# A change to a kernel

A Trainium2 kernel in Tile. Each change is traced through the code before it is run; then its result is given, and at the end why.

## The inputs

From the reference program:

~~~python
D_MODEL = 1024
BATCH = 1
SEQ = 256
DEPTH = 1
D_MIX = D_MODEL
D_CONV = D_MIX // 2
CONV_GROUPS = 8
D_GLA = D_MIX - D_CONV
GLA_HEADS = 4
HEAD_V = D_GLA // GLA_HEADS
HEAD_K = HEAD_V // 2
D_GLA_K = GLA_HEADS * HEAD_K
GATE_RANK = 16
GATE_NORMALIZER = 16.0
CHUNK = 64
D_FF = 2816
CONV_WIDTH = 3
EPS = 1e-6
SPLIT_SIZES = (D_CONV, D_CONV, D_CONV,
               D_GLA_K, D_GLA_K, D_GLA, D_GLA,
               GATE_RANK, GATE_RANK)
D_IN = sum(SPLIT_SIZES)
QBLK = 128
P_DIM = 256
MLA_HEADS = 8
Q_LORA = 256
KV_LORA = 128
NOPE_D = 64
ROPE_D = 32
V_D = 64
ROPE_THETA = 10000.0
ML_HEADS = 4
ML_HD = 128
ML_W = ML_HEADS * ML_HD
CONV_K = 4
MIX_W = MLA_HEADS * V_D + ML_W
IN_W = Q_LORA + KV_LORA + ROPE_D + ML_W + ML_W + ML_HEADS + ML_HEADS
N_GROUPS = 4
EXPERTS_PER_GROUP = 8
N_EXPERTS = N_GROUPS * EXPERTS_PER_GROUP
TOP_K = 2
D_EXPERT = 256
MOE_BLK = 128
_drawn_inputs = setup_inputs
def setup_inputs(seed=0):
    out = dict(first_inputs(seed))
    for name, value in second_inputs(seed + 1).items():
        if name != "x":
            out[name + "_2"] = value
    return out
def setup_inputs(seed=0):
    import zlib
    import numpy as np
    out = dict(_drawn_inputs(seed))
    spreads = {}
    factors = {'gate_bias_fwd': 2.871,
     'gate_bias_bwd': 2.804,
     'q_norm_g_2': 8.0,
     'kv_norm_g_2': 7.984,
     'conv_b_2': 3.882,
     'b_igate_2': 64.0,
     'mh_norm_g_2': 13.791,
     'ml_skip_2': 24.863,
     'b_router_group_2': 64.0,
     'b_router_expert_2': 42.057,
     'norm_ple_g_2': 64.0,
     'norm_ffn_g_2': 6.189}
    for name, (base, spread) in spreads.items():
        noise = np.random.default_rng([zlib.crc32(name.encode()), seed]).standard_normal(out[name].shape)
        drawn = base * np.exp(spread * noise) if base else spread * noise
        out[name] = jnp.asarray(drawn.astype(out[name].dtype))
    for name, factor in factors.items():
        out[name] = (out[name] * factor).astype(out[name].dtype)
    return out
~~~

## The kernel

This version passes the check below. Parts that the changes do not touch are left out, as marked.

~~~python
import itertools
import math
from contextlib import ExitStack
import numpy as np
import concourse.bass as bass
import concourse.tile as tile
from concourse import mybir
FT = mybir.dt.float32
FR = mybir.dt.float32r
BF = mybir.dt.bfloat16
I32 = mybir.dt.int32
U32 = mybir.dt.uint32
AF = mybir.ActivationFunctionType
OP = mybir.AluOpType
AX = mybir.AxisListType
PSUM = bass.MemoryType.PSUM
T = 256
D = 1024
KT = 8
FF = 22
EPS = 1e-6
QUADS = (4, 6, 8, 10, 12, 14)
BLOCKS = [(4, 6), (0, 1), (2, 3), (8, 10), (12, 14)]
BUSY = (3, 3)
UNITS = [g for b in BLOCKS for g in b]
SPARE = 6
AFTER = UNITS[UNITS.index(SPARE) + 1]
COLS = {}
def _col_layout():
    at = 0
    for name, n in (("g_mix", 8), ("g_mix_post", 8), ("g_ffn", 8), ("g_ffn_post", 8), ("conv_a", 12),
                    ("gate_bias", 4), ("head_norm", 1), ("conv_ffn", 132), ("g_mix2", 8), ("g_q", 2),
                    ("g_kv", 1), ("conv_w", 16), ("conv_b", 4), ("mh_norm", 4), ("ml_skip", 4),
                    ("g_moe", 8), ("g_ple", 8), ("gate_if", 2), ("rope", 4)):
        COLS[name] = (at, n)
        at += n
    return at
NCOL = _col_layout()
WARM = 10
class Act:
    SETS = {AF.Exp: "natural_log_exp_and_others", AF.Ln: "natural_log_exp_and_others", AF.Silu: "silu_and_others",
            AF.Tanh: "silu_and_others", AF.Sin: "silu_and_others"}
    def __init__(self, tc):
        self.tc, self.eng = tc, tc.nc.scalar
        self.dma_start = self.eng.dma_start
        self.now, self.users, self.load, self.block = None, [], None, None
    def order(self, later, earlier):
        self.tc.add_manual_dep(later, earlier.name, mybir.DependencyInfo(mybir.DependencyClass.NoSync,
                                                                         mybir.DependencyReason.DATA), reason="table set")
    def table(self, name):
        b = self.tc.nc.cur_bb
        if b is not self.block:
            self.block, self.users, self.load = b, [], None
        if name != self.now:
            ld = self.eng.preload_act_table_set(name).ins
            for u in self.users:
                self.order(ld, u)
            self.now, self.users, self.load = name, [], ld
    def activation(self, out, in_, func, **kw):
        name = self.SETS.get(func)
        if name:
            self.table(name)
        i = self.eng.activation(out, in_, func, **kw)
        if name:
            if self.load is not None:
                self.order(i.ins, self.load)
            self.users.append(i.ins)
        return i
class Kern:
    def __init__(self, ctx, tc, I, out, dump=None):
        self.ctx, self.tc, self.I, self.out, self.dump = ctx, tc, I, out, dump
        self.keep = None
        self.nc = tc.nc
        self.V, self.A, self.PE, self.SP, self.G = self.nc.vector, Act(tc), self.nc.tensor, self.nc.sync, self.nc.gpsimd
    def col(self, name, i=0, rows=slice(None)):
        at, n = COLS[name]
        return self.cols[rows, at + i:at + i + 1]
    def split(self, hl, src, scale=None, eng=None):
        h, l = hl if isinstance(hl, tuple) else (hl[:, 0], hl[:, 1])
        if scale is None:
            a = self.A.activation(h, src, AF.Copy)
            v = (eng or self.V).tensor_tensor(l, src, h.bitcast(FT), op=OP.subtract)
        else:
            a = self.A.activation(h, src, AF.Copy, scale=scale)
            v = self.V.scalar_tensor_tensor(l, src, scale, h.bitcast(FT), op0=OP.mult, op1=OP.subtract)
        return a, v
    def two(self, name, shape):
        return [self.lp.tile(shape, FR, name=name, tag=f"hlA{i}") for i in range(2)]
    def mm3(self, ps, wH, wL, xH, xL, first, last):
        self.mm(ps, wH, xH, first, False)
        self.mm(ps, wH, xL, False, False)
        self.mm(ps, wL, xH, False, last)
    def mm(self, ps, lhsT, rhs, first=True, last=True):
        return self.kept(self.PE.matmul(ps, lhsT, rhs, start=first, stop=last, skip_group_check=True))
    def warm(self, n, ps=None):
        ps = ps or self.bank()
        for _ in range(n):
            self.mm(ps, self.onb, self.onb[:, None].to_broadcast([128, 4, 128]))
        return ps
    def kept(self, i):
        if self.keep:
            if self.keep is not True:
                self.A.order(i.ins, self.keep.ins)
            self.keep = i
        return i
    def rsqrt(self, out, src):
        self.A.activation(out, src, AF.Ln, bias=self.epsc[:, 0:1])
        self.A.activation(out, out, AF.Exp, scale=-0.5)
    def acc(self, name="acc"):
        return self.pp.tile([128, 512], FT, name=name, tag="acc", bufs=4)
    def bank(self, name="mm"):
        return self.pp.tile([128, 512], FT, name=name, tag="mm", bufs=4)
    def stream_init(self, raw, hl):
        self.raw_bufs, self.hl_bufs = raw, hl
        self.pages, self.where = [], []
        self.n_load = self.n_prep = self.n_take = 0
        self.raw_t, self.hl_t, self.raw_loads = {}, {}, []
        for _ in range(3):
            self.wring.tile([128, 2, 1024], FR, name="hl", tag="hl", bufs=hl)
    def stream_add(self, dram, n_units):
        for u in range(n_units):
            if u % 2 == 0:
                self.pages.append((dram[u // 2], min(2, n_units - u)))
            self.where.append((len(self.pages) - 1, u % 2))
    def _load(self):
        j = self.n_load
        if j < len(self.pages):
            src, n = self.pages[j]
            t = self.raws.tile([128, 2048], FT, name="raw", tag="raw", bufs=self.raw_bufs)
            if j:
                self.raw_loads.append(self.SP.dma_start(t[:, 0:n * 1024], src[:, 0:n * 1024]))
            else:
                self.first_page = [(t[:, a:b], src[:, a:b]) for a, b in ((0, 512), (512, 1024), (1024, 2048))]
            self.raw_t[j] = t
            self.n_load += 1
    def _prep(self, eng=None):
        u = self.n_prep
        pg, i = self.where[u]
        while pg not in self.raw_t:
            self._load()
        hl = self.wring.tile([128, 2, 1024], FR, name="hl", tag="hl", bufs=self.hl_bufs)
        for a in (0, 512) if u == 0 else (0,):
            b = 512 if u == 0 else 1024
            self.prepared = self.split(hl[:, :, a:a + b], self.raw_t[pg][:, i * 1024 + a:i * 1024 + a + b], eng=eng)
        self.hl_t[u] = hl
        self.n_prep += 1
        if i == self.pages[pg][1] - 1:
            del self.raw_t[pg]
            while self.n_load < min(len(self.pages), pg + 1 + self.raw_bufs):
                self._load()
    def take(self):
        u = self.n_take
        while self.n_prep <= u:
            self._prep()
        self.n_take += 1
        return self.hl_t.pop(u)
    def pump(self, after=(), most=4, eng=None, ahead=3):
        for _ in range(min(most, self.n_take + ahead - self.n_prep, len(self.where) - self.n_prep)):
            self._prep(eng)
            self.keep_after(self.prepared, after)
    def keep_after(self, later, earlier):
        for a, b in zip(later, earlier):
            self.A.order(a.ins, b.ins)
    def strips(self, extra=None, bank=None):
        bank = bank or self.bank
        ps = [bank(), bank()]
        for j in range(4):
            w = self.take().rearrange("p a (k n) -> p a k n", k=2)
            for k in range(2):
                kt = 2 * j + k
                if extra:
                    extra(kt)
                passes = (0, self.xH), (1, self.xH), (0, self.xL)
                if self.n_take <= 2:
                    passes = passes[0], passes[2], passes[1]
                for i, (wh, x) in enumerate(passes):
                    for s in range(4):
                        self.last_mm = self.mm(ps[s // 2][:, (s % 2) * T:(s % 2 + 1) * T],
                                               w[:, wh, k, s * 128:(s + 1) * 128], x[:, kt],
                                               kt + i == 0 and s % 2 == 0, kt + i == KT + 1)
            self.pump()
        return [p.rearrange("p (a t) -> p a t", a=2) for p in ps]
    def rows_product(self, acc, hls, acts, first, last):
        for b in range(4):
            for i, (hl, a) in enumerate(zip(hls, acts)):
                for s in range(2):
                    ms = slice((2 * b + s) * 128, (2 * b + s + 1) * 128)
                    self.mm3(acc[b][:, s * T:(s + 1) * T], hl[:, 0, ms], hl[:, 1, ms], a[:, 0], a[:, 1],
                             first and i == 0 and s == 0, last and i == len(hls) - 1)
    def run(self):
        tc, ctx = self.tc, self.ctx
        self.const = ctx.enter_context(tc.tile_pool(name="const", bufs=1))
        self.pp = ctx.enter_context(tc.tile_pool(name="psum", bufs=1, space=PSUM))
        dram = ctx.enter_context(tc.tile_pool(name="dram", bufs=1, space=bass.MemoryType.DRAM))
        self.pl_dram = dram.tile([128, 2 * D], FT, name="pl_dram")
        self.raws = ctx.enter_context(tc.tile_pool(name="raws", bufs=1, side="right", reuse_waits="tile"))
        self.wring_cm = tc.tile_pool(name="wring", bufs=1, side="right")
        self.wring = self.wring_cm.__enter__()
        self.stream_init(3, 4)
        self.stream_add(self.I["w1"], 100)
        self.stream_add(self.I["w2"], 15)
        self.stream_add(self.I["w_o"], 8)
        self.lp = ctx.enter_context(tc.tile_pool(name="long", bufs=1, reuse_waits="tile"))
        with tc.tile_pool(name="b1", bufs=1) as self.b1:
            bm_cm = tc.tile_pool(name="bm", bufs=1)
            self.bm = bm_cm.__enter__()
            self.mixer(bm_cm)
            if self.dump != "x1":
                self.feed_forward()
        if self.dump in ("x1", "x2"):
            if self.dump == "x2":
                self.b2c_cm.__exit__(None, None, None)
            self.wring_cm.__exit__(None, None, None)
            return
        self.block2()
    def consts(self):
        V, G, c = self.V, self.G, self.const
        jp = self.bm.tile([128, 128], I32, name="jp")
        G.iota(jp, pattern=[[1, 128]], base=0, channel_multiplier=-1)
        self.ident = c.tile([128, 128], FT, name="ident")
        V.tensor_scalar(self.ident, jp, 0, None, op0=OP.is_equal)
        self.ident1 = self.bm.tile([128, 128], FT, name="ident1")
        V.tensor_scalar(self.ident1, self.ident, 1.0, None, op0=OP.add)
        self.upper = self.bm.tile([128, 128], I32, name="upper")
        V.tensor_scalar(self.upper, jp, 0, None, op0=OP.is_gt)
        self.upb = c.tile([128, 128], BF, name="upb")
        V.tensor_scalar(self.upb, jp, 0, None, op0=OP.is_gt)
        G.memset(self.onesh, 1.0 / 128)
    def mixer(self, bm_cm):
        V, A, G, PE, SP = self.V, self.A, self.G, self.PE, self.SP
        I, b1, c, bm = self.I, self.b1, self.const, self.bm
        mm, mm3, col = self.mm, self.mm3, self.col
        self.cols = c.tile([128, NCOL], FT, name="cols")
        xT = self.xT = c.tile([128, KT, T], FT, name="xT", tag="c8")
        self.onb = c.tile([128, 128], BF, name="onb")
        V.memset(self.onb, 1.0)
        self.keep = True
        self.warm(WARM)
        self.keep = None
        lr_raw = bm.tile([128, KT, 32], FT, name="lr_raw")
        gup = bm.tile([128, 512], FT, name="gup")
        SP.dma_start(xT[:, 0:2], I["xT"][:, 0:2])
        A.dma_start(self.cols, I["cols"])
        self._load()
        SP.dma_start(*self.first_page[0])
        SP.dma_start(lr_raw, I["w_lr"])
        SP.dma_start(*self.first_page[1])
        for j in range(1, 4):
            if j == 2:
                SP.dma_start(*self.first_page[2])
            SP.dma_start(xT[:, 2 * j:2 * j + 2], I["xT"][:, 2 * j:2 * j + 2])
        self._load()
        self._load()
        ones = c.tile([128, 2, 128], FT, name="ones", tag="ones")
        self.onesD, self.onesh = ones[:, 0], ones[:, 1]
        G.memset(self.onesD, 1.0 / D)
        self.epsc = c.tile([128, 2], FT, name="epsc")
        G.memset(self.epsc[:, 0:1], EPS)
        G.memset(self.epsc[:, 1:2], 1.0)
        xHL = self.two("xHL", [128, KT, T])
        sq = b1.tile([128, KT, T], FT, name="sq", tag="w8", bufs=3)
        lrw = bm.tile([128, 2, KT, 32], FR, name="lrw")
        self.split(lrw, lr_raw)
        for kt in range(KT):
            self.split((xHL[0][:, kt], xHL[1][:, kt]), xT[:, kt], col("g_mix", kt))
            if kt == 1:
                self._prep()
            if kt == 3:
                self._prep()
        V.memset(gup, 0.0)
        SP.dma_start(gup[0:32], I["gate_up"])
        for kt in range(0, KT, 2):
            A.activation(sq[:, kt:kt + 2], xT[:, kt:kt + 2], AF.Square)
        self.fold(sq)
        self.consts()
        xH, xL = self.xH, self.xL = xHL
        rb = bm.tile([128, T], FT, name="rb")
        rb2 = bm.tile([128, T], FT, name="rb2")
        rb_b2 = rb[:, None, :].to_broadcast([128, 2, T])
        rb2_b2 = rb2[:, None, :].to_broadcast([128, 2, T])
        lrT = bm.tile([128, T], FT, name="lrT")
        V.memset(lrT, 0.0)
        p_lr = self.acc()
        def lr(kt):
            if kt == 6:
                self.norm_factor(rb)
            mm3(p_lr[0:32, 0:T], lrw[:, 0, kt], lrw[:, 1, kt], xH[:, kt], xL[:, kt], kt == 0, kt == KT - 1)
        pq, pk = self.strips(lr)
        V.tensor_tensor(lrT[0:32], p_lr[0:32, 0:T], rb[0:32], op=OP.mult)
        ppre = [self.acc(), self.acc()]
        for s in range(4):
            mm(ppre[s // 2][:, (s % 2) * T:(s % 2 + 1) * T], gup[:, s * 128:(s + 1) * 128], lrT)
        q = bm.tile([128, 2, T], FT, name="q")
        k = bm.tile([128, 2, T], FT, name="k")
        V.scalar_tensor_tensor(q, pq, 0.125, rb_b2, op0=OP.mult, op1=OP.mult)
        V.tensor_tensor(k, pk, rb_b2, op=OP.mult)
        V.tensor_tensor(rb2, rb, rb, op=OP.mult)
        mn = bm.tile([128, 4, T], FT, name="mn", tag="g4", bufs=6)
        e = bm.tile([128, 4, T], FT, name="e", tag="g4", bufs=6)
        cum = bm.tile([128, 4, 2, 128], FT, name="cum", tag="g4", bufs=6)
        cm = bm.tile([128, 4, 2, 128], FT, name="cm", tag="g4", bufs=6)
        ep = bm.tile([128, 4, T], FT, name="ep", tag="g4", bufs=6)
        en = bm.tile([128, 4, T], FT, name="en", tag="g4", bufs=6)
        fac = bm.tile([128, 4], FT, name="fac")
        qd = bm.tile([128, 2, 2, T], FT, name="qd", tag="m4", bufs=5)
        kd = bm.tile([128, 2, 2, T], FT, name="kd", tag="m4", bufs=5)
        for s in range(4):
            src = ppre[s // 2][:, (s % 2) * T:(s % 2 + 1) * T]
            A.activation(e[:, s], src, AF.Abs, bias=col("gate_bias", s))
            V.tensor_scalar(mn[:, s], src, col("gate_bias", s), 0.0, op0=OP.add, op1=OP.min)
        A.activation(e, e, AF.Exp, scale=-1.0)
        A.activation(e, e, AF.Ln, bias=self.epsc[:, 1:2])
        for s in range(4):
            for h in range(2):
                o_, m_, e_ = cum[:, s, h], mn[:, s, h * 128:(h + 1) * 128], e[:, s, h * 128:(h + 1) * 128]
                if s >= 2:
                    o_, m_, e_ = o_[:, ::-1], m_[:, ::-1], e_[:, ::-1]
                V.tensor_tensor_scan(out=o_, data0=m_, data1=e_, initial=0.0, op0=OP.add, op1=OP.subtract)
        for d, m in ((0, 63), (1, 64)):
# ... lines 320 to 333 left out
        for u in range(4):
            hl = self.take().rearrange("p a (k m) -> p a k m", k=2)
            for j in range(2):
                kt = 2 * u + j
                for h in range(2):
                    mm3(pv[h], xH[:, kt, h * 128:(h + 1) * 128], xL[:, kt, h * 128:(h + 1) * 128],
                        hl[:, 0, j], hl[:, 1, j], kt == 0, kt == KT - 1)
            self.pump()
        prt = self.bank()
        for h in range(2):
            PE.transpose(prt[:, h * 128:(h + 1) * 128], rb[:, h * 128:(h + 1) * 128], self.ident)
        rcol = bm.tile([128, 2], FT, name="rcol")
        v = bm.tile([128, 2, 512], FT, name="v", tag="m4", bufs=5)
# ... lines 347 to 349 left out
        sgo = bm.tile([128, 4, T], FT, name="sgo", tag="m4", bufs=5)
# ... lines 351 to 353 left out
        at = bm.tile([128, 2, 2, 2, 128], FT, name="at")
# ... lines 355 to 366 left out
        ktok = bm.tile([128, 4, 128], FT, name="ktok")
# ... lines 368 to 374 left out
        st = bm.tile([128, 4, T], FT, name="st", tag="m4", bufs=5)
        G.memset(st, 0.0)
        def states(d):
            ps_ = self.bank()
            for s in range(2):
                n = 2 * d + s
                mm(ps_[:, s * T:(s + 1) * T], ktok[:, n], v[:, d, s * T:(s + 1) * T])
            for s in range(2):
                n = 2 * d + s
                for p in range(2):
                    r = slice(p * 64, p * 64 + 64)
                    V.tensor_scalar(st[r, n, p * 128:(p + 1) * 128],
                                    ps_[r, s * T + p * 128:s * T + (p + 1) * 128], fac[r, n:n + 1], None,
                                    op0=OP.mult)
        yHL = [self.lp.tile([128, 2, 4, T], FR, name="yHL", tag=f"hlB{i}") for i in range(2)]
        cvt = lambda n: bm.tile([128, 2, T], FT, name=n, tag="cv", bufs=5)
        def conv_out(i0, u, pb):
            a = cvt("ca")
            for i in range(2):
                A.activation(a[:, i], u[:, i], AF.Copy, scale=col("conv_a", 4 + i0 + i))
                V.scalar_tensor_tensor(a[:, i, 1:], u[:, i, :-1], col("conv_a", i0 + i), a[:, i, 1:], op0=OP.mult,
                                       op1=OP.add)
                V.scalar_tensor_tensor(a[:, i, :-1], u[:, i, 1:], col("conv_a", 8 + i0 + i), a[:, i, :-1], op0=OP.mult,
                                       op1=OP.add)
            V.tensor_tensor(a, a, rb_b2, op=OP.mult)
            V.tensor_tensor(a, pb, a, op=OP.mult)
            self.split(yHL[0][:, :, i0:i0 + 2], a)
# ... lines 402 to 407 left out
        osq = bm.tile([128, 4, T], FT, name="osq", tag="g4", bufs=6)
        ro = bm.tile([128, 4, T], FT, name="ro", tag="g4", bufs=6)
        ob = bm.tile([128, 4, T], FT, name="ob", tag="g4", bufs=6)
# ... lines 411 to 421 left out
        def head_norm(g):
            sl = slice(2 * g, 2 * g + 2)
            pog = po[g].rearrange("p (a t) -> p a t", a=2)
            ps_ = self.bank()
            mm(ps_, self.onesh, osq[:, sl].rearrange("p a t -> p (a t)"))
            self.rsqrt(ro[:, sl].rearrange("p a t -> p (a t)"), ps_)
            V.scalar_tensor_tensor(ob[:, sl], pog, col("head_norm"), ro[:, sl], op0=OP.mult, op1=OP.mult)
            V.tensor_tensor(ob[:, sl], ob[:, sl], sgo[:, sl], op=OP.mult)
            self.split(yHL[1][:, :, sl], ob[:, sl])
# ... lines 431 to 437 left out
        pHL = bm.tile([128, 2, 2, T], FR, name="pHL", tag="g4", bufs=6)
# ... lines 439 to 448 left out
        self.pl = self.lp.tile([128, 2, D], FT, name="pl", tag="hlB0")
# ... lines 450 to 453 left out
    def boundary(self, acc, xT, g_post, g_next, xHL, fill):
        V, A, b1, mm, col = self.V, self.A, self.b1, self.mm, self.col
        sq = b1.tile([128, KT, T], FT, name="sqy", tag="w8", bufs=3)
        y = b1.tile([128, KT, T], FT, name="yg", tag="w8", bufs=3)
# ... lines 458 to 470 left out
        r = b1.tile([128, T], FT, name="rp", tag="rp", bufs=2)
        self.rsqrt(r, ps[:, 0:T])
        self.sq = b1.tile([128, KT, T], FT, name="sqx", tag="w8", bufs=3)
        before = {}
        def seq(eng, i):
            if eng in before:
                A.order(i.ins, before[eng].ins)
            before[eng] = i
        def scaled(e, k):
            eng = dict(V=V, G=self.G)[e]
            n = k.stop - k.start
            seq(e, eng.tensor_tensor(y[:, k], y[:, k], r[:, None].to_broadcast([128, n, T]), op=OP.mult))
        def added(e, k):
            eng = dict(V=V, G=self.G)[e]
            seq(e, eng.tensor_tensor(xT[:, k], y[:, k], xT[:, k], op=OP.add))
        def halves(kt):
            a, v = self.split((xHL[0][:, kt], xHL[1][:, kt]), xT[:, kt], col(g_next, kt))
            seq("A", a)
            seq("V", v)
            if kt % 2:
                seq("A", A.activation(self.sq[:, kt - 1:kt + 1], xT[:, kt - 1:kt + 1], AF.Square))
            return a, v
# ... lines 493 to 512 left out
    def fold(self, sq):
        for b in range(1, 4):
            self.G.tensor_tensor(sq[:, 0:2], sq[:, 0:2], sq[:, 2 * b:2 * b + 2], op=OP.add)
        self.folded = self.G.tensor_tensor(sq[:, 0], sq[:, 0], sq[:, 1], op=OP.add)
        self.sq = sq
    def norm_factor(self, out):
        ps = self.bank()
        before = self.last_mm
        self.A.order(self.mm(ps[:, 0:T], self.onesD, self.sq[:, 0]).ins, before.ins)
        self.rsqrt(out, ps[:, 0:T])
    def feed_forward(self):
        V, A, b1, col, tc = self.V, self.A, self.b1, self.col, self.tc
        ff_cm = tc.tile_pool(name="ff", bufs=1, reuse_waits="tile")
        ff = ff_cm.__enter__()
        self.b2c_cm = tc.tile_pool(name="b2c", bufs=1, side="right", reuse_waits="tile")
        self.b2c = self.b2c_cm.__enter__()
        r2 = b1.tile([128, T], FT, name="rn", tag="rp", bufs=2)
        acc = [self.acc() for _ in range(4)]
        NG = FF // 2
        aHL = {}
        for n in range(NG + 1):
            for m in {NG - 2: (NG - 2, NG - 1), NG - 1: (), NG: ()}.get(n, (n,)):
# ... lines 535 to 538 left out
                u = ff.tile([128, 4, T], FT, name="fu", tag="fu", bufs=2)
                w = ff.tile([128, 4, T], FT, name="fw", tag="fw", bufs=2)
# ... lines 541 to 553 left out
                aHL[m] = ff.tile([128, 2, 2, T], FR, name="aHL", tag="aHL", bufs=3)
# ... lines 555 to 569 left out
        self.r3 = self.b2c.tile([128, T], FT, name="r3")
# ... lines 571 to 577 left out
    def bcast_rows(self, ap, n, rows=128):
        return bass.AP(tensor=ap.tensor, offset=ap.offset, ap=[[0, rows], [1, n]])
    def consts2(self, ff, done):
        V, A, G, SP, c, b2c, I, col = self.V, self.A, self.G, self.SP, self.const, self.b2c, self.I, self.col
        def memset(out, value):
            A.order(G.memset(out, value).ins, self.folded.ins)
        self.w_m = b2c.tile([128, 3, 4, 128], FT, name="w_m")
        SP.dma_start(self.w_m, I["w_m"])
        self.wr = c.tile([128, KT, 36], FT, name="wr")
        SP.dma_start(self.wr, I["w_r"])
        self.br = c.tile([128, 36], FT, name="br")
# ... lines 589 to 592 left out
        pi_ = ff.tile([128, T], I32, name="pos_i", tag="cv", bufs=3)
        SP.dma_start(pi_[r], self.bcast_rows(I["pos"], T, 64))
        cs = self.cs = b2c.tile([128, T], FT, name="cs")
        memset(cs[0:64], 1.0)
        ang = ff.tile([128, T], FT, name="ang", tag="cv", bufs=3)
        kk = ff.tile([128, T], FT, name="kk", tag="cv", bufs=3)
# ... lines 599 to 609 left out
        tri = self.tri = b2c.tile([128, 384], FT, name="tri")
# ... lines 611 to 614 left out
        sel = self.sel = b2c.tile([128, 4, 128], FR, name="sel")
        G.tensor_copy(sel[32:36], self.ident[32:36, 32:36, None].to_broadcast([4, 4, 128]))
        rep = self.rep = b2c.tile([128, 64], FT, name="rep")
# ... lines 618 to 620 left out
        mrow = self.mrow = b2c.tile([128, 128], BF, name="mrow")
        mcol = self.mcol = b2c.tile([128, 2, 512], BF, name="mcol")
# ... lines 623 to 627 left out
        self.rows = b2c.tile([128, 3, T], FT, name="rows")
        memset(self.rows, 0.0)
    def embedding(self, pHL, stage):
        self.SP.dma_start(stage, self.I["pT"])
        return self.split(pHL, stage)
    def ple(self, n, pHL):
        hl = self.take().rearrange("p a (k n) -> p a k n", k=2)
        ns = slice(n * 512, (n + 1) * 512)
        for t in range(2):
            ts = slice(t * 128, (t + 1) * 128)
            ps = self.bank()
            for kt in range(2):
                self.mm3(ps, pHL[:, 0, kt, ts], pHL[:, 1, kt, ts], hl[:, 0, kt], hl[:, 1, kt], kt == 0, kt == 1)
            i = self.A.activation(self.pl[:, t, ns], ps, AF.Copy, scale=0.5)
            self.keep_after((i,), self.soon)
        self.pump(self.mark)
    def block2(self):
        tc = self.tc
        V, A, G, PE, SP = self.V, self.A, self.G, self.PE, self.SP
        mm, mm3, col = self.mm, self.mm3, self.col
        lp = self.lp
        ring = self.ctx.enter_context(tc.tile_pool(name="ring0", bufs=1, reuse_waits="tile"))
        self.first = {j: ring.tile([128, 2048], FT, name="pg", tag=f"pg{j}") for j in (15, 16)}
        self.rings = {j: ring for j in self.first}
        b2_cm = tc.tile_pool(name="b2", bufs=1, reuse_waits="tile")
# ... lines 653 to 656 left out
        rr = b2.tile([128, 2, T], FT, name="rr")
        cHL = b2.tile([128, 2, 3, T], FR, name="cHL")
        fz, iz, fe, bb, ur = [b2.tile([128, T], FT, name=n, tag="k1", bufs=5) for n in ("fz", "iz", "fe", "bb", "ur")]
        xm = b2.tile([128, 4, T + 3], FT, name="xm")
        qT = b2.tile([128, 8, T], FT, name="qT")
        kT = b2.tile([128, 8, T], FT, name="kT")
        first_p = [b2.tile([128, 512], FT, name="p", tag="p", bufs=5)]
        first_pt = [b2.tile([128, 384], FT, name="pt", tag="pt", bufs=3)]
        va = b2.tile([128, 2, 512], FT, name="va")
        first_mx = [b2.tile([128, 2, 4], FT, name="mx", tag="mx", bufs=6)]
        pmi, pcq = self.strips()
        self.norm_factor(r3)
        cc = b2.tile([128, 3, T], FT, name="cc", tag="a4", bufs=2)
        csq = b2.tile([128, 3, T], FT, name="csq", tag="a4", bufs=2)
# ... lines 671 to 680 left out
        mxHL = b2.tile([128, 2, T], FR, name="mxHL")
# ... lines 682 to 707 left out
        xc = b2.tile([128, 4, T], FT, name="xc")
        sz = b2.tile([128, 4, T], FT, name="sz")
# ... lines 710 to 720 left out
        for b, ps in enumerate(pz):
            V.tensor_tensor(sz[:, 2 * b:2 * b + 2], ps, r3b, op=OP.mult)
        hl = self.take()
        for h in range(4):
            ps = self.bank()
            for s in range(2):
                ws = slice((2 * h + s) * 64, (2 * h + s + 1) * 64)
                mm3(ps[0:64, s * T:(s + 1) * T], hl[:, 0, ws], hl[:, 1, ws], cHL[:, 0, 0], cHL[:, 1, 0], True, True)
            keys = A.activation(kT[0:64, 2 * h:2 * h + 2], ps[0:64].rearrange("p (a t) -> p a t", a=2), AF.Copy)
        for h in range(2):
            ps = self.bank()
            t = slice(h * 128, (h + 1) * 128)
            mm3(ps, cHL[:, 0, 0, t], cHL[:, 1, 0, t], hl[:, 0, 512:], hl[:, 1, 512:], True, True)
            V.tensor_copy(va[:, h], ps)
        self.pump()
        csb = cs[:, None].to_broadcast([128, 2, T])
        for u in range(2):
            hl = self.take().rearrange("p a (h k m) -> p a h k m", h=4, k=2)
            for h in range(4):
                if h % 2 == 0:
                    ps = self.bank()
                for k in range(2):
                    mm3(ps[:, (h % 2) * T:(h % 2 + 1) * T], hl[:, 0, h, k], hl[:, 1, h, k], cHL[:, 0, 1 + k],
                        cHL[:, 1, 1 + k], k == 0, k == 1)
                if h % 2:
# ... lines 746 to 752 left out
        SC = 1.0 / math.sqrt(96)
        def soft(t, h0):
# ... lines 755 to 761 left out
            mx = first_mx.pop() if first_mx else b2.tile([128, 2, 4], FT, name="mx", tag="mx", bufs=6)
            V.tensor_reduce(mx[:, 0, 0:n], pv, axis=AX.X, op=OP.max)
            V.tensor_scalar(mx[:, 0, 0:n], mx[:, 0, 0:n], -SC, None, op0=OP.mult)
            p = first_p.pop() if first_p else b2.tile([128, 512], FT, name="p", tag="p", bufs=5)
# ... lines 766 to 771 left out
        def attend(hp, p0, p1):
            po = self.acc()
            for s in range(2):
# ... lines 775 to 779 left out
                pt = first_pt.pop() if first_pt else b2.tile([128, 384], FT, name="pt", tag="pt", bufs=3)
# ... lines 781 to 789 left out
        mq = b2.tile([128, 4, T], FT, name="mq", tag="a4", bufs=2)
        mk = b2.tile([128, 4, T], FT, name="mk", tag="a4", bufs=2)
        mv = b2.tile([128, 2, 4, 129], FT, name="mv")
        G.memset(mv[:, :, :, 128:129], 1.0)
        def ml_qk():
            for n, dst in ((0, mq), (1, mk)):
                for h in range(4):
                    if h % 2 == 0:
                        ps = self.acc()
                    mm(ps[:, (h % 2) * T:(h % 2 + 1) * T], w_m[:, n, h], xc[:, h])
                    if h % 2:
                        A.activation(dst[:, h - 1:h + 1], ps.rearrange("p (a t) -> p a t", a=2), AF.Copy)
            for h in range(4):
                V.tensor_scalar(xc[:, h], xc[:, h], col("ml_skip", h), None, op0=OP.mult)
        gc = b2.tile([128, 2, 2, 4], FT, name="gc")
        def ml_v():
            for t in range(2):
                ps = self.bank()
                for h in range(4):
                    mm(ps[:, h * 128:(h + 1) * 128], xm[:, h, 3 + t * 128:3 + (t + 1) * 128], w_m[:, 2, h])
                A.activation(mv[:, t, :, 0:128], ps.rearrange("p (h e) -> p h e", h=4), AF.Copy)
            pco = self.bank()
            for n, r in ((0, 0), (1, 2)):
                for t in range(2):
                    PE.transpose(pco[:, (2 * n + t) * 128:(2 * n + t + 1) * 128], rows[:, r, t * 128:(t + 1) * 128],
                                 self.ident)
            V.tensor_copy(gc.rearrange("p n t h -> p (n t) h"), pco.rearrange("p (a k) -> p a k", a=4)[:, :, 32:36])
        ams = {}
        def ml_scores(h):
# ... lines 819 to 824 left out
            w = b2.tile([128, 384], FT, name="mw", tag="mw", bufs=2)
# ... lines 826 to 829 left out
            am = ams[h] = b2.tile([128, 384], FT, name="am", tag="am", bufs=3)
            V.scalar_tensor_tensor(am, ps[:, 0:384], 128.0 ** -0.5, w, op0=OP.mult, op1=OP.mult)
        def ml_out(hp):
            pn = [self.bank(), self.bank()]
            dn = b2.tile([128, 4], FT, name="dn", tag="dn", bufs=2)
            st = b2.tile([128, 4, 6], FT, name="bst", tag="bst", bufs=2)
            mv_ = b2.tile([128, 4, 2], FT, name="bmv", tag="bmv", bufs=2)
            vr = b2.tile([128, 4], FT, name="vr", tag="vr", bufs=2)
            hn = b2.tile([128, 2, 2, 128], FT, name="hn", tag="hn", bufs=2)
# ... lines 839 to 869 left out
            o = b2.tile([128, 2, T], FT, name="mo", tag="mo")
# ... lines 871 to 893 left out
        ring = self.ctx.enter_context(tc.tile_pool(name="ring", bufs=1, reuse_waits="tile"))
        self.first.update({j: ring.tile([128, 2048], FT, name="pg", tag=f"pg{j}") for j in range(13)})
# ... lines 896 to 903 left out
        def part(t, n, kts, c0=0, c1=512):
            ts, ns = slice(t * 128, (t + 1) * 128), slice(n * 512 + c0, n * 512 + c1)
            for kt in kts:
                mm3(acc[t][n][:, c0:c1], yH[:, kt, ts], yL[:, kt, ts], hls[kt][:, 0, ns], hls[kt][:, 1, ns], False,
                    kt == KT - 1)
# ... lines 909 to 937 left out
        route = self.route(0, lp.tile([128, 180], FT, name="route"))
# ... lines 939 to 959 left out
    def seq(self, e, i, n=None):
        for j in [i] if n is None else itertools.islice(i, n):
            if e in self.seqs:
                self.A.order(j.ins, self.seqs[e].ins)
            self.seqs[e] = j
    def x3_init(self, ps):
        self.x3_ps = ps
        self.x3 = self.const.tile([128, 2, D], FT, name="x3", tag="c8")
        self.x3T = self.raws.tile([128, 2, KT, 128], FT, name="x3T", tag="raw", bufs=self.raw_bufs)
        self.ss = self.lp.tile([128, 5], FT, name="ss")
        self.r4 = self.lp.tile([128, 2], FT, name="r4")
        self.logits, self.routed = {}, {}
        self.pk = self.lp.tile([128, 2, 32], BF, name="pk")
        self.pw = self.lp.tile([128, 32], FT, name="pw")
        for e in range(8):
            self.G.memset(self.pw[:, e::8], 0.5 ** e)
    def x3_rows(self, t, n, c0=0, c1=512):
        return self.V.tensor_copy(self.x3[:, t, n * 512 + c0:n * 512 + c1], self.x3_ps[t][n][:, c0:c1])
    def x3_squares(self, t, n, junk):
        return self.A.activation(junk[:, 4 * n:4 * n + 4].rearrange("p k m -> p (k m)"), self.x3_ps[t][n], AF.Square,
                                 accum_out=self.ss[:, 2 * t + n:2 * t + n + 1])
    def x3_factor(self, t):
        s1, r = self.ss[:, 2 * t:2 * t + 1], self.r4[:, t:t + 1]
        i = [self.V.tensor_tensor(s1, s1, self.ss[:, 2 * t + 1:2 * t + 2], op=OP.add),
             self.A.activation(r, s1, AF.Ln, bias=self.epsc[:, 0:1], scale=1.0 / D),
             self.A.activation(r, r, AF.Exp, scale=-0.5)]
        if t:
            for e, j in zip((self.V, self.A, self.A), i):
                self.seq(e, j)
    def x3_columns(self, t, n, k0=0, k1=4, pt=None):
        pt = pt or self.bank()
        for k in range(k0, k1):
            kt = 4 * n + k
            self.kept(self.PE.transpose(pt[:, k * 128:(k + 1) * 128], self.x3[:, t, kt * 128:(kt + 1) * 128], self.ident))
        return self.A.activation(self.x3T[:, t, 4 * n + k0:4 * n + k1],
                                 pt[:, k0 * 128:k1 * 128].rearrange("p (k m) -> p k m", k=k1 - k0), AF.Copy)
    def x3_logits(self, t, kts):
        if t not in self.logits:
            self.logits[t] = self.bank()
        for kt in kts:
            self.mm(self.logits[t][:, 0:36], self.x3T[:, t, kt], self.wr[:, kt], kt == 0, kt == KT - 1)
    slots = ["hlB0", "hlB1", 15, 16, 0, "raw", 3, 1, 2, 4, 5, 6, 12, 11, 9, 7, 8, 10, "raw", 13, "hlA0", "hlA1", 14, "raw"]
    NS = len(slots)
    def page_init(self):
        self.n_page, self.last_page = 0, None
        self.order, self.done, self.tiles = [], set(), {}
        self.pHL = self.lp.tile([128, 2, 2, T], FR, name="pHL", tag="hlB1")
        self.keep_after(self.embedding(self.pHL, self.pl[:, 1, 512:].rearrange("p (k t) -> p k t", k=2)), self.mark)
        self.todo, down = [], []
        for g in UNITS:
            up = [k for j in range(4) for k in self.places(g, j)]
            self.todo += down + up if g == AFTER else up + down
            down = [k for j in (4, 5) for k in self.places(g, j)]
        self.todo += down
        self.epages = {}
    @staticmethod
    def places(g, j):
        return [(g, j), (g + 1, j)] if g in QUADS else [(g, j)]
    def page(self, src, dt=FT):
        j = self.slots[self.n_page % self.NS]
        self.n_page += 1
        if j == "raw":
            t = self.raws.tile([128, 2048], dt, name="px", tag=j, bufs=self.raw_bufs)
        elif j in ("hlA0", "hlA1", "hlB0", "hlB1"):
            t = self.lp.tile([128, 2048], dt, name="pb", tag=j)
        else:
            t = self.first.pop(j, None) or self.rings[j].tile([128, 2048], dt, name="pg", tag=f"pg{j}")
# ... lines 1027 to 1032 left out
    def load_pages(self, n=None):
        if n is None:
            n = self.NS + next((i for i, k in enumerate(self.order) if k not in self.done), len(self.order))
        while self.todo and self.n_page < n:
            g, j = k = self.todo.pop(0)
            src = self.I["we"][12 * g + j:12 * g + j + 7:6].rearrange("e p n -> p e n")
            self.tiles[k] = self.page(src)
            self.epages[k] = self.tiles[k].rearrange("p (e k n) -> p e k n", e=2, k=2)
            self.order.append(k)
    def used(self, g, parts):
        self.done.update(k for j in parts for k in self.places(g, j))
    def rsqrt_col(self, pool, out, x, n):
        V = self.V
        yi = pool.tile([128, n], I32, name="rs_i", tag="rs_i", bufs=2)
        t = pool.tile([128, n], FT, name="rs_t", tag="rs_t", bufs=2)
        V.tensor_scalar(yi, x.bitcast(I32), 1, None, op0=OP.logical_shift_right)
        V.tensor_scalar(yi, yi, -1, 0x5f3759df, op0=OP.mult, op1=OP.add)
        y = yi.bitcast(FT)
        for i in range(3):
            V.tensor_tensor(t, y, y, op=OP.mult)
            V.scalar_tensor_tensor(t, t, -0.5, x, op0=OP.mult, op1=OP.mult)
            V.scalar_tensor_tensor(out, t, 1.5, y, op0=OP.add, op1=OP.mult)
            y = out
    def moe(self):
        tc, lp = self.tc, self.lp
        V, A, G, PE, I = self.V, self.A, self.G, self.PE, self.I
        mm, col, seq = self.mm, self.col, self.seq
        ctx = self.ctx
        ring = ctx.enter_context(tc.tile_pool(name="ring2", bufs=1, reuse_waits="tile"))
        self.first.update({j: ring.tile([128, 2048], FT, name="pg", tag=f"pg{j}") for j in (13, 14)})
        self.rings.update({j: ring for j in (13, 14)})
        mp = self.mp = ctx.enter_context(tc.tile_pool(name="moe", bufs=1, side="right", reuse_waits="tile"))
        pages, load_pages = self.epages, self.load_pages
        load_pages(self.NS)
        def places(b, base=0):
            n = 32 if BLOCKS[b][0] in QUADS else 64
            ic = self.const.tile([128, T], FT, name="ic", tag="ones")
            G.iota(ic.rearrange("p (e r) -> p e r", r=n), pattern=[[256, T // n], [1, n]], base=base, channel_multiplier=0,
                   allow_small_or_imprecise_dtypes=True)
            return ic
        ics = [places(0, 512 * UNITS[0])]
        ie = mp.tile([1, 32], BF, name="ie")
        G.iota(ie, pattern=[[256, 32]], base=0, channel_multiplier=0, allow_small_or_imprecise_dtypes=True)
        ig = mp.tile([128, 8], FT, name="ig")
        G.iota(ig, pattern=[[1024, 8]], base=0, channel_multiplier=0, allow_small_or_imprecise_dtypes=True)
        upb, onb = self.upb, self.onb
        x3, r4 = self.x3, self.r4
        scr = mp.tile([128, 308], FT, name="scr", tag="y")
        jo = scr[:, 0:128].rearrange("p (t n e) -> p t n e", t=2, n=2)
        pk = self.pk
        cw = mp.tile([128, 4, 2], FT, name="cw")
        gh0 = mp.tile([128, 2, T], FT, name="gh", tag="gh")
        def one_hot(ic, gh, t, c0, c1):
            yield V.tensor_scalar(gh[:, t], ic, c0, None, op0=OP.is_equal)
            yield V.scalar_tensor_tensor(gh[:, t], ic, c1, gh[:, t], op0=OP.is_equal, op1=OP.add)
        prk = self.logits[1]
        def ranks(t):
            at = prk[:, 64 + 32 * t:96 + 32 * t]
            mm(at, onb[0:1], ie, True, False)
            if t:
                mm(at, onb, pk[:, 0], False, False)
                gather_mm(0, 2, 0)
            mm(at, upb, pk[:, t], False, True)
        def codes(t):
            for n in range(2):
                yield V.scalar_tensor_tensor(jo[:, t, n], self.routed[t][0][:, n], 1.0, prk[:, 64 + 32 * t:96 + 32 * t],
                                             op0=OP.mult, op1=OP.mult, accum_out=cw[:, n, t:t + 1])
            yield from one_hot(ics[0], gh0, t, cw[:, 0, t:t + 1], cw[:, 1, t:t + 1])
        ghs, xgs = {0: gh0}, {}
        gps = {}
        def gather_mm(b, k2, t):
            gh = ghs[b]
            ps = gps.get((b, k2)) or gps.setdefault((b, k2), self.bank())
            for k in range(2):
                kt = 2 * k2 + k
                mm(ps[:, k * T:(k + 1) * T], x3[:, t, kt * 128:(kt + 1) * 128], gh[:, t], t + k == 0, t == 1)
        def gather(b, k2, pin=lambda e, i: None):
            if b not in xgs:
                xgs[b] = [mp.tile([128, KT, 128], FT, name="xg", tag="xg", bufs=2) for _ in range(2)]
# ... lines 1112 to 1143 left out
        counts = mp.tile([1, 34], I32, name="counts")
# ... lines 1145 to 1160 left out
        cg = self.const.tile([128, 2, 2, 8], FT, name="cg", tag="br")
        acc = self.x3_ps
        gts = {}
        def code(b, n, t):
            at = BLOCKS[b][0] // 2
            return cg[:, n, t, at:at + 1] if b else cw[:, n, t:t + 1]
        def gather_prep(b):
            ghs[b] = mp.tile([128, 2, T], FT, name="gh", tag="gh")
            if b == 1 or (BLOCKS[b][0] in QUADS) != (BLOCKS[b - 1][0] in QUADS):
                ics.append(places(b))
            for t in range(2):
                list(one_hot(ics[-1], ghs[b], t, code(b, 0, t), code(b, 1, t)))
        def weights(i):
            w = mp.tile([128, 2, 2, 128], FT, name="w", tag="y")
            ic = ics[-1][:, (i % 2) * 128:(i % 2 + 1) * 128]
            for t in range(2):
                for n in range(2):
                    V.tensor_scalar(w[:, t, n], ic, code(i // 2, n, t), cw[:, 2 + n, t:t + 1], op0=OP.is_equal, op1=OP.mult)
                V.tensor_tensor(w[:, t, 0], w[:, t, 0], w[:, t, 1], op=OP.add)
            return w
        def weights_t(i, w):
            ps = self.bank()
            for t in range(2):
                self.kept(PE.transpose(ps[:, t * 128:(t + 1) * 128], w[:, t, 0], self.ident))
            gts[UNITS[i]] = mp.tile([128, T], FT, name="gt", tag="gt", bufs=2)
            A.activation(gts[UNITS[i]], ps[:, 0:T], AF.Copy)
        ys = {}
        def experts(g):
            if g in QUADS:
                return [(slice(32 * i, 32 * i + 32), g + i // 2, i % 2) for i in range(4)]
            return [(slice(64 * e, 64 * e + 64), g, e) for e in range(2)]
        def up(g, ps=None, kts=range(KT)):
            at = UNITS.index(g)
            xg = xgs[at // 2][at % 2]
            ps = ps or self.bank()
            for kt in kts:
                for es, pg, e in experts(g):
                    mm(ps[es], xg[:, kt, es], pages[pg, kt // 2][:, e, kt % 2], kt == 0, kt == KT - 1)
            if kts[-1] == KT - 1:
                self.used(g, range(4))
            return ps
        def glu(ps):
            a = self.const.tile([128, T], FT, name="ea", tag="wr")
            A.activation(a, ps[:, 0:T], AF.Silu)
            V.tensor_tensor(a, ps[:, T:2 * T], a, op=OP.mult)
            return a
        def act_t(a):
            ps = self.bank()
            for f in range(2):
                self.kept(PE.transpose(ps[:, f * 128:(f + 1) * 128], a[:, f * 128:(f + 1) * 128], self.ident))
            at = mp.tile([128, 2, 128], FT, name="eat", tag="eat")
            V.tensor_copy(at, ps[:, 0:T].rearrange("p (f s) -> p f s", f=2))
            return at
        def down(g, at, busy=0):
            y = ys[g] = mp.tile([128, D], FT, name="y", tag="y")
# ... lines 1216 to 1230 left out
        def scatter(g, n):
            gt, y = gts[g], ys[g]
            for t in range(2):
                mm(acc[t][n], gt[:, t * 128:(t + 1) * 128], y[:, n * 512:(n + 1) * 512], False, g == UNITS[-1])
        def scatters(g):
            for n in range(2):
                scatter(g, n)
# ... lines 1238 to 1304 left out
        def first(out, x, m, compare):
            n = x.shape[-1]
            yield V.tensor_reduce(m, x, axis=AX.X, op=OP.max)
            yield V.scalar_tensor_tensor(eq[:, 0:n], x, m, pw[:, 0:n], op0=OP.is_equal, op1=OP.mult, accum_out=s)
            yield V.tensor_scalar(out, eq[:, 0:n], 2.0, s, op0=OP.mult, op1=compare)
# ... lines 1310 to 1318 left out
    def overflow(self, acc, cw, counts):
        tc, nc = self.tc, self.nc
        most = nc.values_load(counts[:, 33:34], min_val=0, max_val=T + 32)
        with tc.If(most > 64):
            self.more_places(2 * QUADS[0], 4 * len(QUADS), 32, 32, 1, acc, cw, counts)
            most = nc.values_load(counts[:, 32:33], min_val=0, max_val=T)
            with tc.If(most > 64):
                self.more_places(0, 32, 64, 96, 2, acc, cw, counts)
    def more_places(self, first, n_experts, rank, n, chunks, acc, cw, counts):
        V, A, G, PE, SP, I, mp = self.V, self.A, self.G, self.PE, self.SP, self.I, self.mp
        mm, col = self.mm, self.col
        pg = [self.tiles[k] for j in (4, 5) for k in self.places(SPARE, j)]
        NS = n * chunks
        ids = pg[3][:, 1536:1536 + NS]
        G.iota(ids, pattern=[[1, NS]], base=first * 256 + rank, channel_multiplier=0, allow_small_or_imprecise_dtypes=True)
        with self.tc.For_i(first, first + n_experts, 1) as e:
            count = self.nc.values_load(counts[:, bass.ds(e, 1)], min_val=0, max_val=T)
            with self.tc.If(count > rank):
# ... lines 1337 to 1339 left out
                gh = mp.tile([128, 2, NS], FT, name="gho", tag="gh")
# ... lines 1341 to 1351 left out
                for q in range(chunks):
# ... lines 1353 to 1356 left out
                    gt = mp.tile([128, T], FT, name="gto", tag="gt", bufs=2)
                    for t in range(2):
                        w = mp.tile([128, 2, n], FT, name="wo", tag="y")
# ... lines 1360 to 1366 left out
                    a = self.const.tile([128, T], FT, name="eao", tag="wr")
# ... lines 1368 to 1372 left out
                    at = mp.tile([128, 2, n], FT, name="eato", tag="eat")
                    V.tensor_copy(at, pt[:, 0:2 * n].rearrange("p (f s) -> p f s", f=2))
                    y = mp.tile([128, D], FT, name="yo", tag="y")
# ... lines 1376 to 1386 left out
    def tail(self, acc, wpg, down, scatter):
        lp, mp = self.lp, self.mp
        V, A, PE, SP, I = self.V, self.A, self.PE, self.SP, self.I
        gf = mp.tile([128, D], FT, name="gf", tag="xg", bufs=2)
        SP.dma_start(gf, self.bcast_rows(I["g_final"], D))
        last = self.last
        def seq(e, i):
            A.order(i.ins, last[e].ins)
            last[e] = i
            return i
        def split(hl, src, scale=None):
            for e, i in zip("AV", self.split(hl, src, scale)):
                seq(e, i)
        hls = [self.page(None, FR).rearrange("p (a n) -> p a n", a=2) for _ in range(KT)]
        def weight(kt):
            split(hls[kt], wpg[kt // 2][:, (kt % 2) * 1024:(kt % 2 + 1) * 1024], self.col("g_ple", kt))
        x4 = self.page(None).rearrange("p (t n) -> p t n", t=2)
        if self.dump == "x4":
# ... lines 1405 to 1408 left out
            return
        xHL = [self.page(None, FR).rearrange("p (a n) -> p a n", a=2) for _ in range(2)]
        ss = mp.tile([128, 4], FT, name="ss5")
        tmp = mp.tile([128, 2, 512], FT, name="tmp", tag="xg", bufs=2)
        r5 = mp.tile([128, 2], FT, name="r5")
        half = [slice(0, 512), slice(512, 1024)]
        def transposed(t, n):
            ps = self.bank()
            for k in range(4):
                kt = 4 * n + k
                self.kept(PE.transpose(ps[:, k * 128:(k + 1) * 128], x4[:, t, kt * 128:(kt + 1) * 128], self.ident))
            return xHL[t][:, :, half[n]], ps
        def product(ps, t, ns, kt):
            ks = slice(kt * 128, (kt + 1) * 128)
            self.mm3(ps, xHL[t][:, 0, ks], xHL[t][:, 1, ks], hls[kt][:, 0, ns], hls[kt][:, 1, ns], kt == 0, kt == KT - 1)
# ... lines 1424 to 1433 left out
        def squares(t):
            for n in range(2):
                seq("A", A.activation(tmp[:, n], x4[:, t, half[n]], AF.Square, accum_out=ss[:, 2 * t + n:2 * t + n + 1]))
            s1 = ss[:, 2 * t:2 * t + 1]
            V.tensor_tensor(s1, s1, ss[:, 2 * t + 1:2 * t + 2], op=OP.add)
            V.tensor_scalar(s1, s1, 4.0 / D, 4 * EPS, op0=OP.mult, op1=OP.add)
            self.rsqrt_col(mp, r5[:, t:t + 1], s1, 1)
# ... lines 1441 to 1461 left out
        s6 = mp.tile([128, 4], FT, name="s6")
        r6 = mp.tile([128, 2], FT, name="r6")
        turn = iter((0, 1) * 3)
        def piece(ps, t, ns):
            th = tmp[:, next(turn), 0:ns.stop - ns.start]
            seq("A", A.activation(th, ps, AF.Tanh, scale=r5[:, t:t + 1]))
            seq("V", V.scalar_tensor_tensor(th, th, 1.0, self.pl[:, t, ns], op0=OP.add, op1=OP.mult))
            seq("V", V.tensor_tensor(x4[:, t, ns], x4[:, t, ns], th, op=OP.add))
            return th
        def gain(eng, t, ns):
            eng.tensor_tensor(x4[:, t, ns], x4[:, t, ns], gf[:, ns], op=OP.mult)
# ... lines 1473 to 1507 left out
def _strip(w, cols):
    k = w.shape[0] // 128
    return w[:, cols].reshape(k, 128, -1).transpose(1, 0, 2)
def _unit(a):
    return np.ascontiguousarray(a).reshape(128, 1024)
def _pages(units):
    assert len(units) % 2 == 0
    u = np.stack(units).reshape(len(units) // 2, 2, 128, 1024).transpose(0, 2, 1, 3)
    return np.ascontiguousarray(u).reshape(len(units) // 2, 128, 2048)
def layout(x):
    f = np.float32
    g = {k: np.asarray(v) for k, v in x.items()}
    A = {}
    A["xT"] = np.ascontiguousarray(g["x"][0].T.reshape(8, 128, T).transpose(1, 0, 2))
    cols = np.zeros((128, NCOL), f)
    def put(name, a):
        at, n = COLS[name]
        a = np.asarray(a, f)
        cols[:a.shape[1], at:at + n] = a.reshape(n, -1).T
# ... lines 1527 to 1548 left out
    cols[64:128, at] = np.tile(inv, 4)
# ... lines 1550 to 1563 left out
    def four(w, starts):
        c4 = _strip(w, np.concatenate([ar(at, at + 128) for at in starts]))
        units.extend(_unit(c4[:, 2 * j:2 * j + 2]) for j in range(4))
# ... lines 1567 to 1578 left out
    NG = FF // 2
# ... lines 1580 to 1621 left out
def kernel(**inputs):
# ... lines 1623 to 1626 left out
    aps = {k: nc.dram_tensor("in_" + k, a.shape, mybir.dt.from_np(a.dtype), kind="ExternalInput").ap()
           for k, a in arrays.items()}
    out = nc.dram_tensor("out", (128, 2, D), FT, kind="ExternalOutput").ap()
# ... lines 1630 to 1636 left out
~~~

## The check

Each version is built for the chip and then run in the instruction-level simulator with its race detector on. The run must end, and the outputs must be finite and agree with the reference within bounds. A version can fail by a data race, a semaphore race, a deadlock, NaN or inf, wrong values, a read of memory that it has not written, or a refusal by the build. The simulator fills memory that was never written with NaN and refuses most reads of bytes that still belong to an earlier tile. Tile gives a tile its slot at its first write; tiles of one tag take their slots in the order in which the code first writes them, while other ready work may be reordered; a deadlock over slots is found when the kernel is built.

## Change 1, to the kernel above

~~~diff
--- before.py
+++ after.py
@@ -116,7 +116,7 @@
         self.n_load = self.n_prep = self.n_take = 0
         self.raw_t, self.hl_t, self.raw_loads = {}, {}, []
         for _ in range(3):
-            self.wring.tile([128, 2, 1024], FR, name="hl", tag="hl", bufs=hl)
+            self.G.memset(self.wring.tile([128, 2, 1024], FR, name="hl", tag="hl", bufs=hl)[0:1, 0, 0:1], 0.0)
     def stream_add(self, dram, n_units):
         for u in range(n_units):
             if u % 2 == 0:
~~~

### Trace

1. The diff has one hunk, in `stream_init`. Three times, a tile `[128, 2, 1024]` FR of tag "hl" in pool `wring` (right side, `bufs=hl`, here 4) was only named; now each gets a GpSimd `memset` of element `[0:1, 0, 0:1]` to 0.0. Buffers touched: the slots of tag "hl". No PSUM bank, shape of a later tile, or index changes.

2. Slots before the change. Tile gives a tile its slot at its first write. The three old tiles were never written, so they held no slot. Now each is written once, so each takes a slot: tiles h0, h1, h2 occupy three of the four "hl" slots, 8 KiB per partition each. Four slots of 2 x 1024 x 4 = 8192 bytes were already set aside by `bufs=hl`, so the pool does not grow.

3. Order of first writes in the tag. `self.stream_init(3, 4)` stands in `run` directly after `self.wring` is entered and before `mixer`. The memsets are therefore the first three writes of tag "hl", in code order. The `_prep` tiles follow: unit 0 in `mixer` at `kt == 1`, unit 1 at `kt == 3`, then those of `take` and `pump`. No earlier "hl" tile is held, so the memsets wait on nothing.

4. Is a slot returned? The handle is a temporary: `self.wring.tile(...)[0:1, 0, 0:1]` passes to `memset` and is dropped. A tile's release depends on all its accessors, and the only accessor is the memset. Unit 0 gets the fourth slot or a freed one. Unit 1 needs h0's release, which needs the memset on GpSimd to finish. Does that memset wait on anything downstream? It has no input and no manual dependency, so no cycle forms; unit 1, 2 and 3 can reuse the three slots, and units 4 onward reuse those of units 0 onward as in the base.

5. First trips by hand: h0→slot 0, h1→slot 1, h2→slot 2, unit 0→slot 3, unit 1→slot 0 after memset h0, unit 2→slot 1 after memset h1, unit 3→slot 2, unit 4→slot 3 after the matmuls of unit 0. A middle trip, unit 60, takes the slot of unit 56, whose matmuls end earlier; by default `pump` keeps `n_prep` at most `n_take + 3`. The last unit, 122 of 123, is the same. The rotation is only shifted by three.

6. Races between the memset and `split`: `A.activation(h, src, AF.Copy)` writes slot 0 on ScalarE after the GpSimd write to partition 0. Tile tracks the slot handover and emits the semaphore. The wait is inserted at the release of h0, so the two writes are ordered.

7. Stale or unwritten bytes: does anything read h0? No name holds it. `_prep` for u == 0 writes `hl[:, :, 0:512]` then `[:, :, 512:1024]`; other units write all 1024 of both halves. Every byte read by `strips` is written by the unit's own split, so the zero at element 0 is overwritten.

8. Legality of the memset: GpSimd writing SBUF is allowed; the Trainium skill lists `memset` among GPSIMD's common operations. The output dtype is FR, float32r, one element on partition 0, start at a 4-byte multiple. Is a memset into float32r refused? The printed code has `G.tensor_copy(sel[32:36], ...)` writing an FR tile from GpSimd, and V and A write FR in `split`, but no memset of an FR tile is printed; those of `onesD`, `epsc`, `st`, `rows` are FT and `onb` is BF. The Trainium skill does not say that float32r is barred for memset. The value 0.0 is exact in either form, and float32r is 4 bytes wide, so the operand has a legal width. This is the residual risk.

9. Names: is `self.G` set before `stream_init`? `Kern.__init__` assigns it, and `run` is called later. GpSimd's neighbours: the three memsets come before `G.memset(self.onesD, ...)` and the iota in `consts`; they only precede them. Their partition range lies in one core and nothing reads across cores.

10. Weighing: slots are obtained and given back without a cycle, writes are ordered by the tracked handover, all bytes read are rewritten, and space is unchanged. The riskiest new access is the memset of an FR tile in a slot that unit 1 then takes; the full rewrite in `self.split(hl[:, :, a:a + b], ...)` and the release on the memset alone close it. The forecast is a pass.

Verdict before the run: it passes the check (chance of passing: 85 in 100).

### Result

The version was refused by the build.

~~~text
AssertionError: memset: ap has dtype dt.float32r, which MEMSET cannot write (the compiler back end fails NEFF generation with NCC_IXCG864, an ISA check); memset a float32 bitcast of the access pattern instead, ap.bitcast(dt.float32), which fills it with the constant's float32 bits (a float32r matmul truncates the low 12 mantissa bits of whatever the tile holds)
  line 1632, in kernel: Kern(ctx, tc, aps, out).run()
  line 199, in run: self.stream_init(3, 4)
  line 119, in stream_init: self.G.memset(self.wring.tile([128, 2, 1024], FR, name="hl", tag="hl", bufs=hl)[0:1, 0, 0:1], 0.0)
~~~

## Trying a fix

The message says that MEMSET cannot write dtype float32r, and asks for a float32 bitcast of the access pattern. Line 119 of the trace-back, in `stream_init`, is the line the change replaced: it passes element `[0:1, 0, 0:1]` of an `FR` tile to `self.G.memset`, and `FR` is `mybir.dt.float32r`. `run` reaches it at line 199 through `self.stream_init(3, 4)`, so the first pass of the three-pass loop stops the build. Step 8 named this risk but took the 4-byte width for enough. A repair can give the memset a float32 output and keep the tile `FR` for the ring. Bitcasting the slice does this; changing the tile's dtype would alter more than needed. The other printed memsets write `FT` or `BF` tiles.

~~~diff
--- before.py
+++ after.py
@@ -117,5 +117,5 @@
         self.raw_t, self.hl_t, self.raw_loads = {}, {}, []
         for _ in range(3):
-            self.G.memset(self.wring.tile([128, 2, 1024], FR, name="hl", tag="hl", bufs=hl)[0:1, 0, 0:1], 0.0)
+            self.G.memset(self.wring.tile([128, 2, 1024], FR, name="hl", tag="hl", bufs=hl)[0:1, 0, 0:1].bitcast(FT), 0.0)
     def stream_add(self, dram, n_units):
         for u in range(n_units):
~~~

The memset now sees a float32 output over the same four bytes, and `split` already uses `h.bitcast(FT)` on slices of such tiles. Three first writes take three of the four "hl" slots; each is released after its memset, so units 1 to 3 can follow, and each unit rewrites its whole tile. Space is unchanged. The remaining risk is a fault in slot order or release that the refusal hid; it looks small. Chance of passing: 88 in 100.

The patched version passed the check.

The run confirms that the float32 view of the slice passes the build and that no second fault stood behind the refusal; it was not run on a chip. The patch cures the fault: the three memsets still give three tiles of tag "hl" their first writes, so the change is kept whole. Nothing is given up, no order is added beyond the change's own, and the printed code shows no other memset to mend.

## Why change 1 failed

A memset is legal only for an output dtype that its instruction can write, and the dtype is that of the access pattern handed to it, whatever the value or the element count. The rule comes from the message. Before the change the three `FR` tiles were only named, so no instruction was built for them. The patched operand covers the same bytes at the same address as float32.

On a chip. The build refuses this version, so no program exists and nothing reaches a chip.

The trace in hindsight. Step 8 went wrong. It came to the deciding operand and asked "Is a memset into float32r refused?", then concluded that "float32r is 4 bytes wide, so the operand has a legal width". It let the width stand in for legality. The `G.tensor_copy` into `sel`, an FR tile, which it cites, is a different instruction and does not show what `memset` can write.

The printed code gave a hint, not the rule: every other printed memset goes to an FT or BF tile (`gup`, `lrT`, `onesh`, `cs`, `mv` and `pw` besides those that the step lists), while FR tiles are written by copies, activations and two-input ops. Step 8 noticed this and filed it as "residual risk".

Step 6 says that the release of a slot orders the next writer; the patched version passes with the same three memsets, which agrees. Step 10 named the right access as riskiest, but closed it by the later rewrite of the bytes and the release, which say nothing about whether the instruction is legal; so its forecast of a pass was wrong.

To carry over. When a change adds a `memset`, check that the instruction can write the dtype of the access pattern it is given: a float32r one is refused when the instruction is built, even though `tensor_copy` and `activation` write such tiles in the same kernel. A float32 bitcast of the access pattern is accepted, and the tile itself may stay float32r.
